# A change to a kernel

A Trainium2 kernel in raw Bass. Each change is traced through the code before it is run; then its result is given, and at the end why.

## The inputs

From the reference program:

~~~python
D_MODEL = 1024
BATCH = 1
SEQ = 512
DEPTH = 1
DEC_BATCH = 8
DEC_SEQ = 1
PAST_LEN = 4096
PAGE_SIZE = 128
N_HEADS_A = 4
DK_A = 128
DV_A = 256
MLSTM_CHUNK = 128
D_B = 1024
N_GROUPS_B = 4
DG_B = D_B // N_GROUPS_B
CHUNK_B = 128
D_FF = 2816
CONV_W = 3
EPS = 1e-6
P_IN = 2 * N_HEADS_A * DK_A + 2 * N_HEADS_A * DV_A + 2 * N_HEADS_A + 2 * D_B + 2 * D_MODEL
kernel_name = "hybrid_mlstm_gmlp_convffn_step"
_drawn_inputs = setup_inputs
def setup_inputs(seed: int = 0) -> dict:
    key = jax.random.key(seed)
    ks = jax.random.split(key, 24)
    nrm = jax.random.normal
    f32 = jnp.float32
    inp = {}
    inp['x_prompt'] = nrm(ks[0], (BATCH, SEQ, D_MODEL), f32)
    inp['x_sample'] = nrm(ks[1], (DEC_BATCH, DEC_SEQ, D_MODEL), f32)
    inp['state_mlstm_C'] = 0.5 * nrm(ks[2], (DEPTH, DEC_BATCH, N_HEADS_A, DV_A, DK_A), f32)
    inp['state_mlstm_n'] = 0.5 * nrm(ks[3], (DEPTH, DEC_BATCH, N_HEADS_A, DK_A), f32)
    inp['state_mlstm_m'] = nrm(ks[4], (DEPTH, DEC_BATCH, N_HEADS_A), f32)
    inp['state_ffn_conv'] = nrm(ks[5], (DEPTH, DEC_BATCH, CONV_W - 1, 2 * D_FF), f32)
    inp['w_in'] = nrm(ks[6], (DEPTH, D_MODEL, P_IN), f32) * D_MODEL ** -0.5
    inp['b_igate'] = -1.0 + 0.1 * nrm(ks[7], (DEPTH, N_HEADS_A), f32)
    inp['b_fgate'] = 3.0 + 0.1 * nrm(ks[8], (DEPTH, N_HEADS_A), f32)
    inp['g_norm1'] = 1.0 + 0.05 * nrm(ks[9], (DEPTH, D_MODEL), f32)
    inp['g_vnorm'] = 1.0 + 0.05 * nrm(ks[10], (DEPTH, D_B), f32)
    inp['w_spatial'] = 0.5 * nrm(ks[11], (DEPTH, N_GROUPS_B, CHUNK_B, CHUNK_B), f32) * CHUNK_B ** -0.5
    inp['b_spatial'] = 1.0 + 0.1 * nrm(ks[12], (DEPTH, N_GROUPS_B, CHUNK_B), f32)
    inp['w_branch_a'] = nrm(ks[13], (DEPTH, N_HEADS_A * DV_A, D_MODEL), f32) * (N_HEADS_A * DV_A) ** -0.5
    inp['w_branch_b'] = nrm(ks[14], (DEPTH, D_B, D_MODEL), f32) * D_B ** -0.5
    inp['w_out'] = nrm(ks[15], (DEPTH, D_MODEL, D_MODEL), f32) * D_MODEL ** -0.5
    inp['g_norm2'] = 1.0 + 0.05 * nrm(ks[16], (DEPTH, D_MODEL), f32)
    inp['w_up'] = nrm(ks[17], (DEPTH, D_MODEL, 2 * D_FF), f32) * D_MODEL ** -0.5
    inp['conv_w'] = nrm(ks[18], (DEPTH, CONV_W, 2 * D_FF), f32) * CONV_W ** -0.5
    inp['conv_b'] = 0.02 * nrm(ks[19], (DEPTH, 2 * D_FF), f32)
    inp['w_down'] = nrm(ks[20], (DEPTH, D_FF, D_MODEL), f32) * D_FF ** -0.5
    inp['g_final'] = 1.0 + 0.05 * nrm(ks[21], (D_MODEL,), f32)
    return inp
def setup_inputs(seed=0):
    import zlib
    import numpy as np
    out = dict(_drawn_inputs(seed))
    spreads = {}
    factors = {'conv_b': 4.364}
    for name, (base, spread) in spreads.items():
        noise = np.random.default_rng([zlib.crc32(name.encode()), seed]).standard_normal(out[name].shape)
        drawn = base * np.exp(spread * noise) if base else spread * noise
        out[name] = __import__('jax').numpy.asarray(drawn.astype(out[name].dtype))
    for name, factor in factors.items():
        out[name] = (out[name] * factor).astype(out[name].dtype)
    return out
~~~

## The kernel

This version passes the check below. Parts that the changes do not touch are left out, as marked.

~~~python
from contextlib import ExitStack
import concourse.bass as bass
from concourse import mybir
F32 = mybir.dt.float32
F32R = mybir.dt.float32r
ALU = mybir.AluOpType
ACT = mybir.ActivationFunctionType
AX_X = mybir.AxisListType.X
P = 128
D_MODEL, SEQ, NB = 1024, 512, 8
NH, DK, DV = 4, 128, 256
NG, D_FF, CONV_W = 4, 2816, 3
EPS = 1e-6
TOK = SEQ + NB
HALF = TOK // 2
KT = D_MODEL // P
# ... lines 17 to 42 left out
PLAIN = 4
HW = KT * P // 2
# ... lines 45 to 47 left out
class At:
# ... lines 49 to 52 left out
    def half(self, extra=0):
        return self.c // 2 + extra if self.i is None else self.i * (self.s // 2) + (self.c // 2 + extra)
    def plus(self, k):
        return At(self.c + k, self.i, self.s)
def hybrid_layer(nc, ins, outs):
    with ExitStack() as ctx:
# ... lines 59 to 66 left out
        def sem(name):
            return ctx.enter_context(nc.semaphore(name))
# ... lines 69 to 138 left out
        xres = at("xres", [P, KT, TOK], Q0)
# ... lines 140 to 142 left out
        wsum = at("wsum", [P, 4, HW], Q0 + 41152)
# ... lines 144 to 164 left out
        ftmp = [nc.alloc_sbuf_tensor_at(f"ftmp{t}", [P, TOK], F32, offset=ftmp_at + 2080 * t) for t in range(2)]
        rbcf = ftmp[0]
# ... lines 167 to 187 left out
        gtmp = st("gtmp", [P, 4, HALF], 0)
# ... lines 189 to 208 left out
        vs = sb("vs", [P, NB, KT])
        hs = sb("hs", [P, NB, KT])
        cq = sb("cq", [P, KT])
        srt = sb("srt", [NB, 12, NH])
        nd = sb("nd", [P, 2, 3])
        out_ps = [ctx.enter_context(nc.psum_tensor(f"out{t}", [P, 2, 512], F32)) for t in range(2)]
        trp = [ctx.enter_context(nc.psum_tensor(f"trp{t}", [P, NC, P], F32)) for t in range(2)]
        aux = ctx.enter_context(nc.psum_tensor("aux", [P, 2, 512], F32))
        scale_copy = trp[0][:, :, :].rearrange("p a b -> p (a b)")[:, 0:2 * CH]
        def gate_cols(t, part=0):
            return t[:, :].rearrange("p (k m) -> p k m", k=KT)[:, :, part * GW:(part + 1) * GW]
        class Pair:
            def __init__(self, q):
                self.q = q
                self.n = [At(S_AY + 2 * PLAIN + 4 * q + t) for t in range(4)]
                self.t0, self.t1 = self.n[0].c % 2, self.n[1].c % 2
                self.j = PLAIN + 2 * q
                self.a, self.d = (out_ps[self.t0][:, r, 0:HALF] for r in range(2))
# ... lines 227 to 233 stand in the diff
            def __init__(self, i):
                self.q = (KT - PLAIN) // 2 + i - 1
                self.i, self.j = i, 2 * i
                self.n = [At(S_DN + 6 * i + t) for t in range(6)]
                self.t0, self.t1 = self.n[0].c % 2, self.n[1].c % 2
                self.p1, self.p6 = (trp[t][:, :, :].rearrange("p a b -> p (a b)")[:, 0:HALF] for t in range(2))
                self.p5, self.p7 = (aux[:, t, 0:HALF] for t in range(2))
                r0, r1 = raw[self.t0], raw[self.t1]
                self.a11, self.a12, self.a21, self.a22 = r0[:, 0:HW], r0[:, HW:], r1[:, 0:HW], r1[:, HW:]
                self.factor = (self.a11, dsum[:, 1, :], dsum[:, 0, :], dsum[:, 2, :], self.a12, dsum[:, 3, :], self.a22)
        pairs_d = [DownPair(i) for i in (1, 2)]
        pairs_w = [Pair(q) for q in range((KT - PLAIN) // 2)]
        def vb_slot(j):
            return At(S_FIRST + j if j < 2 else S_VB + j)
        def piece(q):
            return slice(W_CUTS[q] * P, W_CUTS[q + 1] * P)
        scratch = nc.dram_tensor("scratch", (NB, ROW), F32).ap()
        maxima = nc.dram_tensor("maxima", (NH, SEQ), F32).ap()
# ... lines 252 to 276 left out
        w_loaded = [sem(f"w_loaded{t}") for t in range(2)]
        w_hi = sem("w_hi")
        w_lo = sem("w_lo")
        done = sem("slots_done")
        evac = [sem(f"bank_emptied{t}") for t in range(2)]
# ... lines 282 to 308 left out
        s_bc = [sem(f"row_loaded{t}") for t in range(4)]
        s_scal = sem("sample_scalars_loaded")
        s_cl = [sem(f"C_loaded{t}") for t in range(4)]
        s_cs = [sem(f"C_stored{t}") for t in range(4)]
        s_nst = sem("n_sample_stored")
        s_tq = sem("C_times_q")
        s_kv = sem("kv_products")
        s_cn = sem("C_updated")
        s_stg = sem("unit_staged")
        s_num = sem("unit_numerator")
        s_unit = sem("unit_products_done")
        s_st = sem("state_ready")
        s_rd = sem("unit_denominator")
        s_ht = sem("unit_transposed")
        s_p = sem("ha_product")
        s_hah = sem("ha_hi")
        s_hal = sem("ha_lo")
        s_ms = sem("merged_sum")
        s_mh = sem("merged_hi")
        s_m = sem("merged_lo")
        s_xres = sem("residual_loaded")
        s_bt = sem("x_combinations")
        s_th = sem("x_combinations_hi")
        s_tl = sem("x_combinations_lo")
        s_sw = sem("weight_sums")
        s_ch = sem("factor_hi")
        s_pl = sem("factor_lo")
        s_pd = sem("products_done")
        s_pc = sem("product_copied")
        s_u2 = sem("first_product_sum")
        s_c2 = sem("second_gate_sums")
        s_gs = sem("gate_sigmoids")
        s_dr = sem("down_products_read")
        s_dc = sem("down_product_copied")
        s_nh = sem("branch_half_hi")
        s_nl = sem("branch_half_lo")
        s_x1 = sem("x1_ready")
        s_x2h = sem("x2_hi")
        s_x2 = sem("x2_lo")
        s_acc = sem("norm2_sums")
        s_ss2 = sem("norm2_broadcast")
        s_std2 = sem("norm2_std")
# ... lines 351 to 379 left out
        def evacuated(eng, n):
            eng.wait_ge(evac[n.c % 2], n.half(2))
        block = ctx.enter_context(nc.Block())
        @block.sync
        def _(sp):
            def load(n, src, width=KT * P):
                p = n.c % 2
                if n.c >= 2:
                    sp.wait_ge(w_lo, n(-1))
                sp.dma_start(raw[p][:, 0:width], src).then_inc(w_loaded[p], 16)
            def load_slots(first, last):
                with sp.Fori(0, (last - first) // 2) as i:
# ... lines 392 to 396 left out
            wp = ins["w_slots"]
            def first_load(q):
                sp.dma_start(raw_pair[:, :, piece(q)], wp[1:3, :, piece(q)].rearrange("t p c -> p t c")).then_inc(s_fw[q], 16)
            def load_x(k):
                sp.dma_start(x0[:, k, :], ins["x_all"][:, k, :]).then_inc(s_x[k], 16)
            sp.dma_start(gains[:, :, :], ins["gains"]).then_inc(s_g, 16)
# ... lines 403 to 406 left out
            for t in range(2):
                sp.dma_start(raw[t][:, piece(2)], wp[1 + t][:, piece(2)]).then_inc(w_loaded[t], 16)
            for k in range(5, KT):
                load_x(k)
            sp.dma_start(gb[:, :], ins["gate_b"]).then_inc(s_const, 16)
            load(At(S_GATE), wp[0])
            load_slots(3, S_K)
            sp.wait_ge(s_xn, KT)
            for b in range(4):
                sp.dma_start(c_ring[:, b, :, :], ins["C_state"][b]).then_inc(s_cl[b], 16)
                load(At(S_K + b), wp[S_K + b])
            load_slots(S_V, S_O)
            sp.wait_ge(s_scr, 16)
            sp.dma_start(sc[:, :, :], scratch[:, ROWB:ROW].unsqueeze(0).broadcast_to([P, NB, 4 * NH])).then_inc(s_scal, 16)
            def load_row(b):
                sp.dma_start(rows[b % 4][:, :], scratch[b:b + 1, 0:ROWB].broadcast_to([P, ROWB])).then_inc(s_bc[b % 4], 16)
            for b in range(3):
                load_row(b)
                load(At(S_O + b), wp[S_O + b])
            sp.wait_ge(tr_done, B_UNIT)
            load_row(3)
            load(At(S_O + 3), wp[S_O + 3])
            for b in range(NB):
                t = b % 4
                sp.wait_ge(s_cn, b + 2)
                sp.dma_start(outs["C_sample"][b], c_ring[:, t, :, :]).then_inc(s_cs[t], 16)
                load(At(S_O + 4 + b), wp[S_O + 4 + b])
                if b + 4 < NB:
                    load_row(b + 4)
                    sp.wait_ge(s_cs[t], 16)
                    sp.dma_start(c_ring[:, t, :, :], ins["C_state"][b + 4]).then_inc(s_cl[t], 16)
            load_slots(S_O + 4 + NB, S_AY + 2 * PLAIN)
            for pr in pairs_w:
# ... lines 440 to 447 stand in the diff
                return ins["w_dn"][j, :, DN_CUTS[q] * P:DN_CUTS[q + 1] * P]
            def down_width(q):
                return (DN_CUTS[q + 1] - DN_CUTS[q]) * P
            def load_down(i):
                for s in range(6):
                    load(At(S_DN + 6 * i + s), down_weights(2 * i + s // 3, s % 3), down_width(s % 3))
            load_down(0)
            for pr in pairs_d:
                load(pr.n[0], down_weights(pr.j, 0))
                load(pr.n[1], down_weights(pr.j + 1, 0))
                sp.wait_ge(s_pl, 7 * pr.q + 5)
                sp.dma_start(raw[pr.t0][:, 0:down_width(1)], down_weights(pr.j, 1)).then_inc(w_loaded[pr.t0], 16)
                sp.wait_ge(s_pl, 7 * pr.q + 7)
                sp.dma_start(raw[pr.t1][:, 0:down_width(2)], down_weights(pr.j, 2)).then_inc(w_loaded[pr.t1], 16)
                load(pr.n[4], down_weights(pr.j + 1, 1), down_width(1))
                load(pr.n[5], down_weights(pr.j + 1, 2), down_width(2))
            load_down(3)
            def store_y(a, j0, j1):
                sp.dma_start(outs["y"][:, j0:j1, PARTS[a]], y[:, j0:j1, PARTS[a]]).then_inc(s_yout, 16)
            sp.wait_ge(s_y, Y_DVE[0])
            store_y(0, 0, Y_DVE[0])
            sp.wait_ge(s_yp, KT - Y_DVE[0])
            store_y(0, Y_DVE[0], KT)
            for j0, j1 in ((0, 1), (1, 3), (3, 5), (5, Y_DVE[1])):
                sp.wait_ge(s_y, Y_DVE[0] + j1)
                store_y(1, j0, j1)
            sp.wait_ge(s_yout, 16 * 8)
        @block.scalar
        def _(act):
            def A(out, in_, func=ACT.Copy, **kw_):
                return act.activation(out, in_, func, **kw_)
            def split(n, width=KT * P):
                p = n.c % 2
                act.wait_ge(w_loaded[p], n.half(1) * 16)
                if n.c >= 2:
                    act.wait_ge(done, n())
                A(whi[p][:, 0:width], raw[p][:, 0:width]).then_inc(w_hi, 1)
            def ready(n):
                act.wait_ge(done, n(2))
            def apart():
                act.wait_ge(done, 1)
# ... lines 489 to 496 left out
            for k in range(3):
                act.dma_start(x0[:, k, :], ins["x_all"][:, k, :]).then_inc(s_x[k], 16)
            act.wait_ge(s_init, 1)
            table_of_sqrt()
            def first_hi(t, q):
                if q < 2:
                    act.wait_ge(s_fw[q], 16)
                else:
                    act.wait_ge(w_loaded[t], 16)
# ... lines 506 to 513 left out
            for k in range(KT):
                if k == 4:
                    act.wait_ge(w_loaded[0], 32)
                    act.wait_ge(done, At(S_GATE)())
                    A(gate_cols(whi[0]), gate_cols(raw[0])).then_inc(w_hi, 1)
                    A(both(ftmp[0][:, :]), out2(At(S_FIRST))).then_inc(evac[0], 1)
# ... lines 520 to 522 left out
            A(both(ftmp[1][:, :]), out2(At(S_FIRST + 1))).then_inc(evac[1], 1)
# ... lines 524 to 528 left out
            A(both(ghi[:, :]), out_ps[0][0:32 + NH, :, 0:HALF]).then_inc(evac[0], 1)
# ... lines 530 to 532 left out
            def vb_gelu(j):
# ... lines 534 to 537 left out
                A(gvs[:, j, :], ftmp[j % 2][:, SEQ:TOK], ACT.Gelu_apprx_tanh)
                act.drain()
                A(ftmp[j % 2][:, :], ftmp[j % 2][:, :], ACT.Gelu_apprx_tanh).then_inc(s_vbg, 1)
# ... lines 541 to 557 left out
            def q_step(j):
# ... lines 559 to 561 left out
                A(both(qT[:, j, :]), out2(n)).then_inc(evac[n.c % 2], 1)
# ... lines 563 to 569 left out
            def u_step(i, t, first=False):
# ... lines 571 to 580 left out
                A(both(ftmp[t][:, :]), out2(n), ACT.Gelu_apprx_tanh).then_inc(evac[n.c % 2], 1)
                apart()
                act.wait_ge(s_hbp, i * 2 + (t + 1))
                A(hbh[:, j, 0:SEQ], ftmp[t][:, 0:SEQ]).then_inc(s_hbh, 1)
            for t in range(2):
                u_step(0, t, True)
            with act.Fori(1, 4) as i:
# ... lines 588 to 605 left out
            for h in range(NH):
# ... lines 607 to 616 left out
                A(both(ftmp[h % 2][:, :]), out2(n), scale=DK ** -0.5).then_inc(evac[n.c % 2], 1)
# ... lines 618 to 622 left out
            def v_step(i, t, first=False):
# ... lines 624 to 633 left out
                A(both(ftmp[t][:, :]), out2(n)).then_inc(evac[n.c % 2], 1)
# ... lines 635 to 641 left out
            with act.Fori(1, 4) as i:
# ... lines 643 to 645 left out
            def o_step(i, t):
# ... lines 647 to 657 left out
                A(both(so[:, b, :]), out2(n), ACT.Sigmoid).then_inc(evac[n.c % 2], 1)
            with act.Fori(0, 2) as i:
# ... lines 660 to 663 left out
            with act.Fori(0, NC) as c:
                for t in range(4):
# ... lines 666 to 669 left out
                    split(n.plus(2))
                    if t % 2 == 0:
                        ready(n)
                        if t == 0:
                            act.wait_ge(s_hal, 1)
                        A(both(ftmp[t // 2][:, :]), out2(n), ACT.Sigmoid).then_inc(evac[n.c % 2], 1)
                    apart()
                    act.wait_ge(s_p, c * 4 + (t + 2))
                    A(hah[:, 2 * t:2 * t + 2, bass.ds(c * P, P)], so[:, 2 * t:2 * t + 2, bass.ds(c * P, P)])\
                        .then_inc(s_hah, 1)
            def merged_hi(j):
                act.wait_ge(s_ms, j + 1)
                A(mh[:, j, :], merged[:, j, :]).then_inc(s_mh, 1)
            def x_combination_hi(r):
                act.wait_ge(s_bt, r + 1)
                A(th[:, r, :, :], tf[:, r, :, :]).then_inc(s_th, 1)
            def factor_hi(pr, f):
                A(pr.place(whi, f), pr.factor[f]).then_inc(s_ch, 1)
            def first_factors_hi(pr):
# ... lines 689 to 700 stand in the diff
                last = i == PLAIN - 1
                if last:
                    first_factors_hi(pairs_w[0])
                else:
                    split(n.plus(2))
                ready(n)
                A(both(ftmp[0][:, :]), out2(n), ACT.Sigmoid).then_inc(evac[n.c % 2], 1)
                if i == 1:
                    x_combination_hi(0)
                    x_combination_hi(1)
                if last:
                    next_factors_hi(pairs_w[0])
                else:
                    split(n.plus(3))
                merged_hi(i)
                if i == 1:
                    x_combination_hi(2)
                    x_combination_hi(3)
            def ay_pair(pr):
                q, (n0, n1, n2, n3) = pr.q, pr.n
                act.wait_ge(s_pd, 6 * q + 1)
                A(gtmp[:, 0, :], pr.a).then_inc(s_pc, 1)
# ... lines 723 to 743 stand in the diff
                else:
                    first_factors_hi(pairs_w[q + 1])
                merged_hi(pr.j)
                if last:
                    split(At(S_WO + 1))
                else:
                    next_factors_hi(pairs_w[q + 1])
                merged_hi(pr.j + 1)
            for i in range(PLAIN):
                ay_plain(i)
            for pr in pairs_w:
                ay_pair(pr)
            with act.Fori(0, KT // 2) as i:
                for t in range(2):
                    n = At(S_WO + t, i, 2)
                    split(n.plus(2))
                    apart()
                    act.wait_ge(s_x1, i * 2 + (t + 1))
# ... lines 762 to 783 left out
            with act.Fori(1, FT - 1) as i:
                up_step(i)
            up_step(FT - 1, last=True)
            def split_last():
                n = At(N_SLOTS - 1)
                act.wait_ge(w_loaded[n.c % 2], n.half(1) * 16)
# ... lines 790 to 802 left out
            def down_first_factors_hi(pr):
                act.wait_ge(w_loaded[pr.t0], pr.n[0].half(1) * 16)
                act.wait_ge(done, pr.n[0]())
                factor_hi(pr, 0)
                act.wait_ge(s_sw, 4 * pr.q + 4)
                factor_hi(pr, 1)
            def down_pair(pr):
                q, n = pr.q, pr.n
                act.wait_ge(done, n[1]())
                factor_hi(pr, 2)
                factor_hi(pr, 3)
                act.wait_ge(s_pd, 6 * q + 1)
                factor_hi(pr, 4)
                A(dtmp[:, 1, :], pr.p1).then_inc(s_dc, 1)
                act.wait_ge(s_pd, 6 * q + 2)
                factor_hi(pr, 5)
                dn_square(pr.j - 1)
                act.wait_ge(s_pd, 6 * q + 3)
                factor_hi(pr, 6)
                act.wait_ge(w_loaded[pr.t0], n[2].half(1) * 16)
                act.wait_ge(s_pd, 6 * q + 5)
                A(whi[pr.t0][:, 0:HW], raw[pr.t0][:, 0:HW]).then_inc(s_nh, 1)
                act.wait_ge(s_pd, 6 * q + 6)
                A(whi[pr.t0][:, HW:width(1)], raw[pr.t0][:, HW:width(1)]).then_inc(w_hi, 3)
# ... lines 827 to 882 left out
        def _(dve):
# ... lines 884 to 889 left out
            def ready(n):
                dve.wait_ge(done, n(2))
# ... lines 892 to 895 left out
            dve.memset(eps[:, :], EPS).then_inc(done, 1)
            dve.memset(mrun[:, :], 0.0).then_inc(s_init, 1)
            dve.memset(ones[:, :], 1.0).then_inc(evac[0], 1)
            dve.memset(nd[:, :, :], 0.0).then_inc(evac[1], 1)
# ... lines 900 to 936 left out
            def scaled_vb(j):
# ... lines 938 to 941 left out
                TT(both(ftmp[j % 2][:, :]), out2(n), both(rbc1[:, :]), ALU.mult).then_inc(evac[n.c % 2], 1)
            def first_scaled(t):
                evacuated(dve, At(S_FIRST + t))
                TT(ftmp[t][:, :], ftmp[t][:, :], rbc1[:, :], ALU.mult).then_inc(s_v0, 1)
# ... lines 946 to 1032 left out
            def u_step(i, t, last=False):
# ... lines 1034 to 1042 left out
                TT(ftmp[t][:, 0:SEQ], ftmp[t][:, 0:SEQ], trp[t][:, :, :].rearrange("p c t -> p (c t)"), ALU.mult)\
# ... lines 1044 to 1047 left out
                TT(hbl[:, j, 0:SEQ], ftmp[t][:, 0:SEQ], hbh[:, j, 0:SEQ].bitcast(F32), ALU.subtract).then_inc(s_hbl, 1)
# ... lines 1049 to 1132 left out
            with dve.Fori(2, 4) as i:
# ... lines 1134 to 1152 left out
            with dve.Fori(0, 2) as i:
# ... lines 1154 to 1165 left out
            with dve.Fori(0, NC) as c:
                for t in range(4):
# ... lines 1168 to 1182 left out
                    if t % 2 == 1:
# ... lines 1184 to 1187 left out
                        TT(both(merged[:, c * 2 + t // 2, :]), both(ftmp[t // 2][:, :]), out2(n), ALU.mult)\
                            .then_inc(evac[n.c % 2], 1)
# ... lines 1190 to 1198 left out
                dve.wait_ge(s_th, r + 1)
                TT(tl[:, r, :, :], tf[:, r, :, :], th[:, r, :, :].bitcast(F32), ALU.subtract).then_inc(s_tl, 1)
            def branch_gated(n, j, g):
                ready(n)
                TT(both(ftmp[g][:, :]), both(ftmp[g][:, :]), out2(n), ALU.mult).then_inc(evac[n.c % 2], 1)
                dve.drain()
                TT(merged[:, j, :], merged[:, j, :], ftmp[g][:, :], ALU.add).then_inc(s_ms, 1)
            def merged_low(j):
                dve.wait_ge(s_mh, j + 1)
                TT(ml[:, j, :], merged[:, j, :], mh[:, j, :].bitcast(F32), ALU.subtract).then_inc(s_m, 1)
            def factor_low(pr, f):
                dve.wait_ge(s_ch, 7 * pr.q + f + 1)
                TT(pr.place(wlo, f), pr.factor[f], pr.place(whi, f).bitcast(F32), ALU.subtract).then_inc(s_pl, 1)
            def weight_sums(pr):
                for n in pr.n[0:2]:
                    dve.wait_ge(w_loaded[n.c % 2], n.half(1) * 16)
                TT(wsum[:, 0, :], pr.a21, pr.a22, ALU.add).then_inc(s_sw, 1)
                dve.drain()
                TT(wsum[:, 1, :], wsum[:, 0, :], pr.a11, ALU.subtract).then_inc(s_sw, 1)
# ... lines 1218 to 1230 stand in the diff
                    x_sum(0, 0, 0)
                    x_sum(1, 0, 1)
                    x_sum(2, KT // 2, 1)
                if i == 1:
                    dve.drain()
                    x_difference(2, 2, 0)
                    dve.drain()
                    x_difference(3, 3, 2)
                if i == 2:
                    x_combination_low(2)
                    x_combination_low(3)
                evacuated(dve, n.plus(-1))
                branch_gated(n, i, 0)
# ... lines 1244 to 1249 stand in the diff
                if i == 0:
                    x_sum(3, KT // 2, 0)
                    dve.drain()
                    x_difference(0, 1, 0)
                    x_difference(1, 2, 1)
                if i == 1:
                    x_combination_low(0)
                    x_combination_low(1)
            def ay_pair(pr):
# ... lines 1259 to 1309 stand in the diff
                    ready(n)
                    TT(both(x1[:, j, :]), out2(n), both(xres[:, j, :]), ALU.add).then_inc(evac[n.c % 2], 1)
                    dve.drain()
                    dve.nop().then_inc(s_x1, 1)
                    low(n.plus(2))
# ... lines 1315 to 1320 stand in the diff
            def up_step(i, first=False, last=False):
                for t in range(2):
                    n = At(S_UP + t, i, 2)
                    f = i * 2 + t
                    if first and t == 0:
                        dve.memset(up[0][:, 0:2], 0.0)
                        dve.memset(up[1][:, 0:2], 0.0)
                        dve.wait_ge(s_std2, 1)
                        dve.reciprocal(rbc2[:, :], rbc2[:, :])
                        low(n.plus(2))
                        dve.drain()
                    ready(n)
                    if not first:
                        dve.wait_ge(s_nc, i * 2 + (t - 1))
                    TT(both(up[t][:, 2:2 + TOK]), out2(n), both(rbc2[:, :]), ALU.mult).then_inc(evac[n.c % 2], 1)
                    dve.drain()
                    dve.nop().then_inc(s_up, 1)
                    if t == 0 and not first:
# ... lines 1339 to 1352 left out
            with dve.Fori(1, FT - 1) as i:
# ... lines 1354 to 1362 left out
            def dn_sum(n, j):
                ready(n)
                bank = (S_DN + j) % 2
                TT(both(x1[:, j, :]), out_ps[bank][:, :, 0:HALF], both(x1[:, j, :]), ALU.add).then_inc(evac[bank], 1)
# ... lines 1367 to 1380 left out
            def down_weight_sums(pr):
                dve.wait_ge(s_nc, 2 * FT)
                for n in pr.n[0:2]:
                    dve.wait_ge(w_loaded[n.c % 2], n.half(1) * 16)
                TT(dsum[:, 0, :], pr.a21, pr.a22, ALU.add).then_inc(s_sw, 1)
                dve.drain()
                TT(dsum[:, 1, :], dsum[:, 0, :], pr.a11, ALU.subtract).then_inc(s_sw, 1)
                TT(dsum[:, 2, :], pr.a11, pr.a21, ALU.subtract).then_inc(s_sw, 1)
                dve.drain()
                TT(dsum[:, 3, :], pr.a12, dsum[:, 1, :], ALU.subtract).then_inc(s_sw, 1)
            def down_first_factors_low(pr):
                down_weight_sums(pr)
                factor_low(pr, 0)
                factor_low(pr, 1)
            def down_pair(pr):
                q, n, j = pr.q, pr.n, pr.j
                part = lambda t, h: x1[:, j + t, h * HALF:(h + 1) * HALF]
                factor_low(pr, 2)
                factor_low(pr, 3)
                factor_low(pr, 4)
                dn_sum(n[0].plus(-1), j - 1)
                dn_squares(j - 1)
                factor_low(pr, 5)
                factor_low(pr, 6)
                dve.wait_ge(s_dc, pr.i)
                dve.wait_ge(s_pd, 6 * q + 4)
# ... lines 1407 to 1412 left out
                TT(wlo[pr.t0][:, 0:HW], raw[pr.t0][:, 0:HW], whi[pr.t0][:, 0:HW].bitcast(F32), ALU.subtract).then_inc(s_nl, 1)
# ... lines 1414 to 1417 left out
                TT(wlo[pr.t0][:, HW:width(1)], raw[pr.t0][:, HW:width(1)], whi[pr.t0][:, HW:width(1)].bitcast(F32), ALU.subtract)\
# ... lines 1419 to 1489 left out
        def _(pool):
# ... lines 1491 to 1500 left out
            pool.wait_ge(done, At(S_VB + 2)(2))
# ... lines 1502 to 1504 left out
            pool.dma_start(ws[:, :, :], ins["w_sT"]).then_inc(s_ws, 16)
            pool.dma_start(gvrow[:, :], ins["g_vrow"].broadcast_to([P, D_MODEL])).then_inc(s_cp, 16)
            pool.dma_start(bs[:, :, :].rearrange("p g t -> p (g t)"), ins["b_s"].broadcast_to([P, NG * P])).then_inc(s_cp, 16)
            pool.dma_start(w00[:, :], ins["w_s00"].broadcast_to([P, NG])).then_inc(s_cp, 16)
# ... lines 1509 to 1511 left out
            def squares(jt, t):
                pool.wait_ge(tre[t], jt.half(2))
# ... lines 1514 to 1518 left out
            with pool.Fori(0, 3) as i:
# ... lines 1520 to 1535 left out
            pool.dma_start(n_s[:, :], ins["n_state"]).then_inc(s_ss, 16)
            pool.dma_start(srt[:, 2, :], ins["m_state"]).then_inc(s_ss, 16)
# ... lines 1538 to 1552 left out
                    pool.wait_ge(s_cn, b)
                pair = lambda a: a.rearrange("p (h a) k -> p h a k", h=NH)
                pool.tensor_tensor(pair(tq[b % 2][:, :, :]), pair(c_ring[:, t, :, :]),
                                   rows[t][:, 512:1024].rearrange("p (h k) -> p h k", h=NH).unsqueeze(2)
                                   .broadcast_to([P, NH, 2, DK]), ALU.mult).then_inc(s_tq, 1)
            pool.wait_ge(s_cn, NB)
            def stage_unit(c, t, first=False):
                if not (first and t < 2):
                    pool.wait_ge(s_unit, c * 4 + (t - 1))
                span = bass.ds(c * P, P) if not isinstance(c, int) else slice(c * P, (c + 1) * P)
                pool.tensor_copy(sds[t % 2][:, :], sd[:, t, c, :])
                pool.tensor_copy(qs[t % 2][:, :], qT[:, t, span])
                pool.tensor_tensor(kw[t % 2][:, :], k_tok[:, c, t, :], wlast[:, c, t:t + 1].broadcast_to([P, P]), ALU.mult)\
                    .then_inc(s_stg, 1)
            for t in range(4):
                stage_unit(0, t, True)
            with pool.Fori(1, NC) as c:
                for t in range(4):
                    stage_unit(c, t)
# ... lines 1572 to 1578 stand in the diff
            pool.wait_ge(s_ffl, 32)
            pool.dma_start(outs["conv_old"], cst[:, :, 1, :]).then_inc(s_out, 16)
            wb = lambda k: cwb[:, :, k:k + 1].broadcast_to([P, 2 * FT, NB])
            pool.tensor_tensor(sconv[:, :, :], cst[:, :, 0, :], wb(0), ALU.mult)
            pool.tensor_tensor(sct[:, :, :], cst[:, :, 1, :], wb(1), ALU.mult)
            pool.drain()
            pool.tensor_tensor(sconv[:, :, :], sconv[:, :, :], wb(3), ALU.add)
            pool.drain()
            pool.tensor_tensor(sconv[:, :, :], sconv[:, :, :], sct[:, :, :], ALU.add).then_inc(s_scv, 1)
            pool.memset(acc[:, :], 0.0)
            pool.drain()
            for j in range(KT):
                pool.wait_ge(s_x1, j + 1)
                pool.tensor_tensor(sqa[:, :], x1[:, j, :], x1[:, j, :], ALU.mult)
                pool.drain()
                pool.tensor_tensor(acc[:, :], acc[:, :], sqa[:, :], ALU.add)
                pool.drain()
            pool.nop().then_inc(s_acc, 1)
            with pool.Fori(0, FT) as i:
# ... lines 1598 to 1611 left out
        def _(pe):
            def MM(*a, **k):
                return pe.matmul(*a, **k)
            def tile(n, hi, lo, k0=0, nk=KT, bank=None, use=None, start=True, stop=True, mid=None, mid_at=3, each=None, end=None):
                p = n.c % 2
                pe.wait_ge(w_lo, n(1))
                if start:
                    pe.wait_ge(evac[p if bank is None else bank], n.half(1) if use is None else use)
# ... lines 1620 to 1631 left out
                m.then_inc(done, 1)
                if end is not None:
                    end()
            def transposes(b, evn, vb=None):
# ... lines 1636 to 1639 left out
                pe.wait_ge(tre[b.c % 2], b.half(1))
                for c in range(NC):
                    m = pe.transpose(trp[b.c % 2][:, c, :], ftmp[b.c % 2][:, c * P:(c + 1) * P], ident[:, :])
# ... lines 1643 to 1650 left out
            pe.wait_ge(evac[0], 1)
            for _ in range(WARM):
                MM(aux[:, 0, 0:P], ones[:, :], ones[:, :], start=True, stop=True)
            def first_pair():
# ... lines 1655 to 1664 left out
                for t in range(2):
                    pe.wait_ge(evac[t], 1)
# ... lines 1667 to 1677 left out
                for t in range(2):
# ... lines 1679 to 1683 left out
                    m.then_inc(done, 1)
            def gate_tile():
                pe.wait_ge(w_lo, At(S_GATE)(1))
                pe.wait_ge(evac[0], At(S_GATE).half(1))
# ... lines 1688 to 1694 left out
                m.then_inc(done, 1)
# ... lines 1696 to 1709 left out
            def spatial(i, t):
                b = At(B_SP + t, i, 2)
                pe.wait_ge(s_vst, i * 2 + (t + 1))
                pe.wait_ge(tre[t], b.half(1))
# ... lines 1714 to 1726 left out
            with pe.Fori(1, 4) as i:
# ... lines 1728 to 1730 left out
            def k_side(h):
# ... lines 1732 to 1736 left out
                for c in range(NC):
                    s = slice(c * P, (c + 1) * P)
                    MM(aux[:, 0, s], ftmp[h % 2][:, s], qT[:, h, s], start=True, stop=True)
# ... lines 1740 to 1750 left out
            with pe.Fori(1, 4) as i:
# ... lines 1752 to 1756 left out
            with pe.Fori(1, 4) as i:
                for t in range(2):
                    tile(At(S_O + t, i, 2), xh, xl)
            def unit_products(c, t, first=False):
                b = At(B_UNIT + t, c, 4)
                pe.wait_ge(s_stg, c * 4 + (t + 1))
                pe.wait_ge(tre[t % 2], b.half(1))
# ... lines 1764 to 1769 left out
            def unit_transposes(c, t):
                b = At(B_UNIT + t, c, 4)
                pe.wait_ge(tre[t % 2], b.half(2))
# ... lines 1773 to 1782 left out
            with pe.Fori(1, NC) as c:
                for t in range(4):
                    by_tile(c, t)
            with pe.Fori(0, PLAIN) as i:
                tile(At(S_AY, i, 2), xh, xl)
                pe.wait_ge(s_hal, NC * NH + 1)
                tile(At(S_AY + 1, i, 2), hah, hal)
            def product(pr, f, o, x_hi, x_lo, last=True):
                pe.wait_ge(s_pl, 7 * pr.q + f + 1)
                wh, wl = pr.place(whi, f), pr.place(wlo, f)
                for k in range(KT // 2):
                    w = slice(k * P, (k + 1) * P)
                    MM(o, wh[:, w], x_hi[:, k, :], start=k == 0, stop=False)
                    MM(o, wh[:, w], x_lo[:, k, :], start=False, stop=False)
                    m = MM(o, wl[:, w], x_hi[:, k, :], start=False, stop=k == KT // 2 - 1 and last)
                return m
            def x_quarter(k, h):
                part = (slice(None), slice(k * KT // 2, (k + 1) * KT // 2), slice(h * HALF, (h + 1) * HALF))
                return xh[part], xl[part]
            def x_combination(r):
                return th[:, r, :, :], tl[:, r, :, :]
            def gate_pair(pr):
# ... lines 1805 to 1821 stand in the diff
                pe.wait_ge(evac[pr.t0], n.half(1))
                for k in range(KT):
                    if k == KT // 2:
                        pe.wait_ge(w_lo, n(1))
                    w = slice(k * P, (k + 1) * P)
                    for wt, x in ((whi[pr.t0], hah), (whi[pr.t0], hal), (wlo[pr.t0], hah)):
                        for a in range(2):
                            m = MM(out_ps[pr.t0][:, a, 0:HALF], wt[:, w], x[:, k, a * HALF:(a + 1) * HALF],
                                   start=k == 0 and wt is whi[pr.t0] and x is hah, stop=k == KT - 1 and wt is wlo[pr.t0])
                m.then_inc(done, 1)
            for pr in pairs_w:
                gate_pair(pr)
                branch_tile(pr)
                tile(pr.n[3], hah, hal)
            tile(At(S_WO), mh, ml, each=s_m)
            tile(At(S_WO + 1), mh, ml)
            with pe.Fori(1, 4) as i:
                for t in range(2):
# ... lines 1840 to 1847 left out
            with pe.Fori(1, FT) as i:
                for t in range(2):
                    tile(At(S_UP + t, i, 2), x2h, x2l)
            def dn_pair(i, first=False, count=6):
                for s in range(count):
# ... lines 1853 to 1857 left out
                    tile(n, acth, actl, k0=DN_CUTS[q], nk=DN_CUTS[q + 1] - DN_CUTS[q], bank=bank,
                         use=At(S_DN + t, i, 2).half(1), start=q == 0, stop=q == 2)
# ... lines 1860 to 1862 left out
            def last_tile():
                c = N_SLOTS - 3
                bank = (S_DN + 1) % 2
                pe.wait_ge(evac[bank], At(S_DN + 1, 3, 2).half(1))
# ... lines 1867 to 1892 left out
            def down_pair(pr):
# ... lines 1894 to 1897 left out
                product(pr, 0, pr.p1, *down_quarter(0, 0)).then_inc(s_pd, 1)
                pe.wait_ge(s_tl, 8)
                product(pr, 1, pr.p6, *down_combination(2)).then_inc(s_pd, 1)
                product(pr, 2, pr.p5, *down_combination(0)).then_inc(s_pd, 1)
                product(pr, 3, pr.p7, *down_combination(1)).then_inc(s_pd, 1)
                pe.wait_ge(evac[S_DN % 2], At(S_DN + pr.j).half(1))
                product(pr, 4, banks[0][:, 0, 0:HALF], *down_quarter(1, 0), last=False).then_inc(s_pd, 1)
                product(pr, 5, banks[0][:, 1, 0:HALF], *down_quarter(1, 1), last=False).then_inc(s_pd, 1)
                pe.wait_ge(evac[(S_DN + 1) % 2], At(S_DN + pr.j + 1).half(1))
                product(pr, 6, banks[1][:, 0, 0:HALF], *down_combination(3), last=False).then_inc(done, 2)
                for s in range(2, 6):
# ... lines 1909 to 1921 left out
                    m.then_inc(done, 1)
# ... lines 1923 to 1948 left out
def kernel(**inputs):
# ... lines 1950 to 1973 left out
    x_all = np.concatenate([a["x_prompt"][0], a["x_sample"][:, 0]], axis=0).T.reshape(KT, P, TOK)
# ... lines 1975 to 1978 left out
    arrays = {
        "w_slots": np.stack(slots), "w_dn": w_dn, "x_all": x_all.transpose(1, 0, 2),
# ... lines 1981 to 1989 left out
    feed, ins, outs = {}, {}, {}
    for name, v in arrays.items():
        v = np.ascontiguousarray(v)
        feed[f"in_{name}"] = v
        ins[name] = nc.dram_tensor(f"in_{name}", v.shape, mybir.dt.from_np(v.dtype), kind="ExternalInput").ap()
    for name, shape in _OUTS.items():
        outs[name] = nc.dram_tensor(f"out_{name}", shape, F32, kind="ExternalOutput").ap()
    hybrid_layer(nc, ins, outs)
# ... lines 1998 to 2012 left out
~~~

## The check

Each version is built for the chip and then run in the instruction-level simulator with its race detector on. The run must end, and the outputs must be finite and agree with the reference within bounds. A version can fail by a data race, a semaphore race, a deadlock, NaN or inf, wrong values, a read of memory that it has not written, or a refusal by the build. The simulator fills memory that was never written with NaN and refuses most reads of bytes that still belong to an earlier tile.

## Change 1, to the kernel above

~~~diff
--- before.py
+++ after.py
@@ -227,7 +227,7 @@
                 self.b, self.c = (out_ps[self.t1][:, r, 0:HALF] for r in range(2))
                 r0, r1 = raw[self.t0], raw[self.t1]
                 self.a11, self.a12, self.a21, self.a22 = r0[:, 0:HW], r0[:, HW:], r1[:, 0:HW], r1[:, HW:]
-                self.factor = (self.a11, self.a22, self.a12, wsum[:, 1, :], wsum[:, 0, :], wsum[:, 2, :], wsum[:, 3, :])
+                self.factor = (self.a11, self.a12, wsum[:, 3, :], wsum[:, 1, :], wsum[:, 0, :], wsum[:, 2, :], self.a22)
             def place(self, w, f):
                 return w[self.t0 if f % 4 < 2 else self.t1][:, (f % 2) * HW:(f % 2 + 1) * HW]
         class DownPair(Pair):
@@ -440,8 +440,9 @@
                 n0, n1, n2, n3 = pr.n
                 load(n0, wp[n0.c])
                 load(n1, wp[n0.c + 2])
-                sp.wait_ge(s_pl, 7 * pr.q + 3)
+                sp.wait_ge(s_sw, 4 * pr.q + 4)
                 sp.dma_start(raw[pr.t0][:, :], wp[n0.c + 1]).then_inc(w_loaded[pr.t0], 16)
+                sp.wait_ge(s_pl, 7 * pr.q + 7)
                 sp.dma_start(raw[pr.t1][:, :], wp[n0.c + 3]).then_inc(w_loaded[pr.t1], 16)
             load_slots(S_WO, S_DN)
             def down_weights(j, q):
@@ -689,12 +690,11 @@
                 act.wait_ge(w_loaded[pr.t0], pr.n[0].half(1) * 16)
                 act.wait_ge(done, pr.n[0]())
                 factor_hi(pr, 0)
-                act.wait_ge(w_loaded[pr.t1], pr.n[1].half(1) * 16)
                 factor_hi(pr, 1)
             def next_factors_hi(pr):
                 act.wait_ge(done, pr.n[1]())
+                act.wait_ge(s_sw, 4 * pr.q + 4)
                 factor_hi(pr, 2)
-                act.wait_ge(s_sw, 4 * pr.q + 4)
                 factor_hi(pr, 3)
             def ay_plain(i):
                 n = At(S_AY + 2 * i)
@@ -723,21 +723,21 @@
                 factor_hi(pr, 4)
                 act.wait_ge(s_pd, 6 * q + 2)
                 factor_hi(pr, 5)
-                act.wait_ge(s_pd, 6 * q + 3)
-                factor_hi(pr, 6)
                 act.wait_ge(s_c2, 2 * q + 1)
                 A(ftmp[0][:, 0:HALF], ftmp[0][:, 0:HALF], ACT.Sigmoid).then_inc(s_gs, 1)
+                act.wait_ge(s_pd, 6 * q + 3)
+                act.wait_ge(w_loaded[pr.t1], n1.half(1) * 16)
+                factor_hi(pr, 6)
+                act.wait_ge(w_loaded[pr.t0], n2.half(1) * 16)
                 act.wait_ge(s_pd, 6 * q + 5)
-                A(gtmp[:, 1, :], pr.c).then_inc(s_pc, 1)
-                act.wait_ge(w_loaded[pr.t0], n2.half(1) * 16)
                 A(whi[pr.t0][:, 0:HW], raw[pr.t0][:, 0:HW]).then_inc(s_nh, 1)
+                act.wait_ge(s_c2, 2 * q + 2)
+                A(ftmp[0][:, HALF:TOK], ftmp[0][:, HALF:TOK], ACT.Sigmoid).then_inc(s_gs, 1)
                 act.wait_ge(s_pd, 6 * q + 6)
                 A(whi[pr.t0][:, HW:], raw[pr.t0][:, HW:]).then_inc(w_hi, 3)
-                act.wait_ge(s_c2, 2 * q + 2)
-                A(ftmp[1][:, :], ftmp[1][:, :], ACT.Sigmoid).then_inc(s_gs, 1)
                 split(n3)
                 evacuated(act, n1)
-                A(ftmp[0][:, HALF:TOK], ftmp[0][:, HALF:TOK], ACT.Sigmoid).then_inc(s_gs, 1)
+                A(ftmp[1][:, :], ftmp[1][:, :], ACT.Sigmoid).then_inc(s_gs, 1)
                 last = pr is pairs_w[-1]
                 if last:
                     split(At(S_WO))
@@ -1218,13 +1218,17 @@
                 TT(wsum[:, 2, :], pr.a11, pr.a21, ALU.subtract).then_inc(s_sw, 1)
                 dve.drain()
                 TT(wsum[:, 3, :], pr.a12, wsum[:, 1, :], ALU.subtract).then_inc(s_sw, 1)
+            def first_gate_sum(pr):
+                dve.wait_ge(s_pc, pr.q + 1)
+                dve.wait_ge(s_pd, 6 * pr.q + 2)
+                TT(ftmp[0][:, 0:HALF], gtmp[:, 0, :], pr.d, ALU.add).then_inc(s_c2, 1)
             def ay_plain(i):
                 n = At(S_AY + 1 + 2 * i)
                 last = i == PLAIN - 1
                 if last:
-                    weight_sums(pairs_w[0])
                     factor_low(pairs_w[0], 0)
                     factor_low(pairs_w[0], 1)
+                    weight_sums(pairs_w[0])
                 else:
                     low(n.plus(1))
                 if i == 0:
@@ -1244,6 +1248,7 @@
                 if last:
                     factor_low(pairs_w[0], 2)
                     factor_low(pairs_w[0], 3)
+                    first_gate_sum(pairs_w[0])
                 else:
                     low(n.plus(2))
                 merged_low(i)
@@ -1259,51 +1264,49 @@
                 q, (n0, n1, n2, n3) = pr.q, pr.n
                 factor_low(pr, 4)
                 factor_low(pr, 5)
-                dve.wait_ge(s_pc, 2 * q + 1)
-                dve.wait_ge(s_pd, 6 * q + 3)
-                TT(ftmp[0][:, 0:HALF], gtmp[:, 0, :], pr.a, ALU.add).then_inc(s_c2, 1)
                 factor_low(pr, 6)
                 dve.wait_ge(s_pd, 6 * q + 4)
                 TT(gtmp[:, 2, :], gtmp[:, 0, :], pr.b, ALU.add).then_inc(s_u2, 1)
-                dve.wait_ge(s_pc, 2 * q + 2)
-                dve.drain()
-                TT(gtmp[:, 3, :], gtmp[:, 2, :], gtmp[:, 1, :], ALU.add)
+                dve.drain()
+                TT(gtmp[:, 1, :], gtmp[:, 2, :], pr.c, ALU.add)
+                dve.wait_ge(s_pd, 6 * q + 5)
+                dve.drain()
+                TT(ftmp[0][:, HALF:TOK], gtmp[:, 1, :], pr.a, ALU.add).then_inc(s_c2, 1)
                 dve.wait_ge(s_nh, q + 1)
                 TT(wlo[pr.t0][:, 0:HW], raw[pr.t0][:, 0:HW], whi[pr.t0][:, 0:HW].bitcast(F32), ALU.subtract).then_inc(s_nl, 1)
                 dve.wait_ge(s_pd, 6 * q + 6)
-                TT(gtmp[:, 2, :], gtmp[:, 2, :], pr.b, ALU.add)
-                dve.drain()
-                TT(ftmp[1][:, 0:HALF], gtmp[:, 2, :], pr.d, ALU.add).then_inc(evac[pr.t0], 1)
-                TT(ftmp[1][:, HALF:TOK], gtmp[:, 2, :], gtmp[:, 1, :], ALU.add).then_inc(s_c2, 1)
+                TT(gtmp[:, 2, :], gtmp[:, 2, :], pr.d, ALU.add)
+                dve.drain()
+                TT(ftmp[1][:, HALF:TOK], gtmp[:, 2, :], pr.a, ALU.add).then_inc(evac[pr.t0], 1)
                 dve.wait_ge(w_hi, n2(1))
                 TT(wlo[pr.t0][:, HW:], raw[pr.t0][:, HW:], whi[pr.t0][:, HW:].bitcast(F32), ALU.subtract).then_inc(w_lo, 3)
                 ready(n1)
-                TT(ftmp[0][:, HALF:TOK], gtmp[:, 3, :], pr.c, ALU.add).then_inc(evac[pr.t1], 1)
+                TT(ftmp[1][:, 0:HALF], gtmp[:, 2, :], pr.b, ALU.add).then_inc(evac[pr.t1], 1)
                 low(n3)
                 last = pr is pairs_w[-1]
-                dve.wait_ge(s_gs, 3 * q + 3)
+                dve.wait_ge(s_gs, 3 * q + 2)
                 branch_gated(n2, pr.j, 0)
                 if last:
                     low(At(S_WO))
                     merged_low(pr.j)
                 else:
+                    factor_low(pairs_w[q + 1], 0)
+                    factor_low(pairs_w[q + 1], 1)
                     weight_sums(pairs_w[q + 1])
-                    factor_low(pairs_w[q + 1], 0)
                     merged_low(pr.j)
-                    factor_low(pairs_w[q + 1], 1)
                 branch_gated(n3, pr.j + 1, 1)
                 if last:
                     low(At(S_WO + 1))
                 else:
                     factor_low(pairs_w[q + 1], 2)
                     factor_low(pairs_w[q + 1], 3)
+                    first_gate_sum(pairs_w[q + 1])
                 merged_low(pr.j + 1)
             for i in range(PLAIN):
                 ay_plain(i)
             for pr in pairs_w:
                 ay_pair(pr)
-            dve.wait_ge(s_xres, 16)
-            with dve.Fori(0, KT // 2) as i:
+            def wo_step(i):
                 for t in range(2):
                     n = At(S_WO + t, i, 2)
                     j = i * 2 + t
@@ -1315,6 +1318,11 @@
                     dve.wait_ge(s_x2h, i * 2 + (t + 1))
                     STT(x2l[:, j, :], x1[:, j, :], gains[:, 2, bass.ds(j, 1)], x2h[:, j, :].bitcast(F32),
                         ALU.mult, ALU.subtract).then_inc(s_x2, 1)
+            dve.wait_ge(s_xres, 16)
+            wo_step(0)
+            dve.wait_ge(s_xres, 32)
+            with dve.Fori(1, KT // 2) as i:
+                wo_step(i)
             def hidden_low(i):
                 dve.wait_ge(s_ah, i + 1)
                 TT(actl[:, i, :], silu[:, :], acth[:, i, :].bitcast(F32), ALU.subtract).then_inc(s_al, 1)
@@ -1572,7 +1580,9 @@
             pool.wait_ge(s_st, NC * NH + 1)
             pool.dma_start(outs["state"], state[:, :, :]).then_inc(s_out, 16)
             pool.wait_ge(done, pairs_w[-1].n[1](2))
-            pool.dma_start(xres[:, :, :], ins["x_all"]).then_inc(s_xres, 16)
+            pool.dma_start(xres[:, 0:2, :], ins["x_all"][:, 0:2, :]).then_inc(s_xres, 16)
+            pool.wait_ge(done, pairs_w[-1].n[3](2))
+            pool.dma_start(xres[:, 2:KT, :], ins["x_all"][:, 2:KT, :]).then_inc(s_xres, 16)
             pool.wait_ge(done, S_WO + 1)
             pool.dma_start(cst[:, :, :, :], ins["conv_state"]).then_inc(s_ffl, 16)
             pool.dma_start(cwb[:, :, :], ins["conv_wb"]).then_inc(s_ffl, 16)
@@ -1805,17 +1815,17 @@
                 q, (n0, n1, n2, n3) = pr.q, pr.n
                 pe.wait_ge(evac[pr.t0], n0.half(1))
                 product(pr, 0, pr.a, *x_quarter(0, 0)).then_inc(s_pd, 1)
+                product(pr, 1, pr.d, *x_quarter(1, 0)).then_inc(s_pd, 1)
+                pe.wait_ge(evac[pr.t1], n1.half(1))
+                product(pr, 2, pr.c, *x_quarter(1, 1)).then_inc(s_pd, 1)
                 pe.wait_ge(s_tl, 4)
-                product(pr, 1, pr.d, *x_combination(3)).then_inc(s_pd, 1)
-                pe.wait_ge(s_pc, 2 * q + 1)
-                product(pr, 2, pr.a, *x_quarter(1, 0)).then_inc(s_pd, 1)
-                pe.wait_ge(evac[pr.t1], n1.half(1))
                 product(pr, 3, pr.b, *x_combination(2)).then_inc(s_pd, 1)
-                product(pr, 4, pr.c, *x_combination(0)).then_inc(s_pd, 1)
+                pe.wait_ge(s_pc, q + 1)
+                product(pr, 4, pr.a, *x_combination(0)).then_inc(s_pd, 1)
+                pe.wait_ge(s_c2, 2 * q + 1)
+                product(pr, 5, pr.d, *x_combination(1)).then_inc(s_pd, 1)
                 pe.wait_ge(s_u2, q + 1)
-                product(pr, 5, pr.b, *x_combination(1)).then_inc(s_pd, 1)
-                pe.wait_ge(s_pc, 2 * q + 2)
-                product(pr, 6, pr.c, *x_quarter(1, 1)).then_inc(done, 2)
+                product(pr, 6, pr.b, *x_combination(3)).then_inc(done, 2)
             def branch_tile(pr):
                 n = pr.n[2]
                 pe.wait_ge(s_nl, pr.q + 1)
~~~

### Trace

1. Hunks in order.
 - `Pair.factor`: seven left factors permuted; `place` unchanged.
 - SP: n2's load into `raw[t0]` waits `s_sw >= 4q+4`; n3's load into `raw[t1]` waits `s_pl >= 7q+7`.
 - ACT `first_factors_hi`/`next_factors_hi`: the `w_loaded[t1]` wait leaves, the `s_sw` wait moves ahead of factor 2.
 - ACT `ay_pair`: the `gtmp[:, 1]` copy goes, sigmoids reordered, `s_pc` becomes one per pair.
 - DVE: `first_gate_sum` is new; `weight_sums` follows factors 0 and 1; the sums use other banks; `s_gs` wait is `3q+2`.
 - DVE `wo_step`: trip 0 peeled, waits `s_xres` 16, then 32.
 - Pool: the `xres` load is split into two DMAs on `s_xres`.
 - PE `gate_pair`: products reordered over out_ps banks a, d, c, b.

2. Do factors still meet their right operands? Formerly a22 met `x_combination(3)`, a12 met quarter (1,0), wsum3 met quarter (1,1), and wsum1/0/2 met combinations 2/0/1. Now f1 is a12 with (1,0), f2 is wsum3 with (1,1), f3 to f5 are wsum1/0/2 with 2/0/1, and f6 is a22 with 3. The products are the same.

3. Do the sums agree? Old results were P1+P(a12); U2=P1+P(wsum1); U2+P(wsum0)+P(wsum3); U3=U2+P(wsum2); U3+P(a22); U3+P(wsum0). New: `gtmp0 + pr.d` is the first; `gtmp0 + pr.b` is U2; `gtmp1 = gtmp2 + pr.c` then `+ pr.a` adds wsum3 and wsum0; `gtmp2 + pr.d` is U3; `+ pr.a` gives the upper half of ftmp[1] and `+ pr.b` (a22) the lower half. All match.

4. Is `raw[t0]` overwritten early? Its readers are factors 0 and 1 and `weight_sums`. DVE does factor_low 0 and 1, each after `s_ch`, then the sums, with `dve.drain()` before the fourth `s_sw`. For q=0 the wait is 4, for q=1 it is 8. `raw[t1]` is last read by factor 6, and `s_pl >= 7q+7` is exactly that. Both close.

5. Weight halves: f0/f4 share t0 low, f1/f5 t0 high, f2/f6 t1 low, f3 t1 high. ACT waits `s_pd` 6q+1, 6q+2 and 6q+3 before factors 4, 5 and 6, and 6q+5, 6q+6 before the n2 halves, so each earlier product is finished.

6. PSUM reuse. Bank a is rewritten by product 4 after `s_pc >= q+1`, its copy. Bank d is rewritten by product 5 after `s_c2 >= 2q+1`, the read in `first_gate_sum`. Bank b is rewritten by product 6 after `s_u2`. Bank c is written once, and read after `s_pd >= 6q+4`. The branch tile waits `evac[t0]`, raised by the last read of a, after a drain behind the read of d. n3 waits `evac[t1]`, raised by the last read of b. The PE writes b while DVE reads a and d, which are separate 2 KiB rows of another tensor. These close.

7. Can the new order deadlock at q=0? DVE factor_low 0, 1 and the sums need ACT's first factors (done >= n0, slot n0-2) and both loads. ACT's next factors wait `s_sw` 4, already met. `first_gate_sum` waits `s_pc` 1 and `s_pd` 2; ACT gets there after `merged_hi(3)`, whose `s_ms` 4 came from `branch_gated` earlier on DVE. PE products 0 and 1 need only `s_pl` 2 and evacuated n0. ACT's `s_c2 >= 1` follows. DVE's `s_c2` 2 precedes its wait for `s_nh`, and ACT raises `s_nh` before waiting for 2. At q=1 the same chain holds with `s_pc` 2, `s_sw` 8, `s_c2` 3 and 4. No cycle.

8. `s_gs >= 3q+2` covers both halves of ftmp[0]. Who orders the ftmp[1] sigmoid before `branch_gated(n3, pr.j + 1, 1)`? `merged_low(pr.j)` lies between on DVE, and waits `s_mh`, which ACT's `merged_hi(pr.j)` raises behind that sigmoid. ACT is strict FIFO per the Trainium skill's PSUM page, and the printed `ay_pair` keeps sigmoid before `merged_hi`. This closes as far as FIFO order carries completion, on which the two ftmp[1] writes of the old code also relied for DVE.

9. `xres` split. Pool issues `xres[:, 0:2, :]` after `done >= n1(2)` with `s_xres` +16, then waits `done >= n3(2)` and issues `xres[:, 2:KT, :]`, also +16 on `s_xres`. DVE runs `dve.wait_ge(s_xres, 16)`, then `wo_step(0)`, which reads `xres[:, 0]` and `xres[:, 1]`. Formerly one DMA made all 16 counts, so 16 meant landed.

10. Is the second DMA held until the first has landed? The only wait between them is on `done`, raised by the PE's matmuls. The branch tile and n3 do not read xres, and nothing before the DVE wait observes `s_xres`. So the first DMA's completion is unordered with the second's issue.

11. Does the DVE pass its wait before the second issue? DVE reaches it after `branch_gated(n3, ...)`, whose `ready(n3)` is the same threshold `done >= n3(2)` that frees Pool. Both DMAs can thus be in flight at the wait. The Trainium skill's DMA page says 16 engines each post +1 independently, and that two DMAs in flight on one semaphore can satisfy an intermediate threshold with a mix, the earlier one still not landed. Eight counts from each would let `wo_step(0)` read stale xres. Being on the same Pool queue gives no order there. The wait for 32 is sound, as it needs all counts.

12. Is this done elsewhere in the printed code? Rings use one semaphore per slot (`s_cl`, `s_bc`, `s_cs`), and `load` waits `w_lo` for consumption before reusing `w_loaded`. `s_yout` is waited for at its total. None of these excuses a wait for 16 of 32.

13. Remaining: `wo_step(0)` with an integer i uses j 0 and 1, and `bass.ds(j, 1)` takes an integer; the loop continues from 1. The second DMA starts later than before, so its bytes are no less free.

14. The Strassen reordering holds in values, banks and waits. The ambiguous `s_xres >= 16` wait is the one fault. Simulated timing would probably land the first DMA long before, so values would be right, but the ordering is missing on every schedule and a race detector over semaphores should report that different increments can meet the wait. The forecast is a semaphore race, with a pass possible if the simulator treats one Pool queue as in order.

Verdict before the run: it fails with a semaphore race (chance of passing: 27 in 100).

### Result

The version failed with a semaphore race.

~~~text
SemaphoreRace: DVE (I-2731) waits for semaphore $197 residual_loaded >= 16, which can be met by Pool (I-3453) (incremented it to 16) and also by Pool (I-3455) (incremented it to 32): on hardware the wait may pass after either.
~~~

## Trying a fix

Steps 9 to 11 found this fault: $197 is `s_xres`, I-2731 the DVE wait for 16, and I-3453 and I-3455 the two Pool loads. A repair must order the second load's increments after the first's sixteen; a Pool wait does so without another semaphore.

~~~diff
--- before.py
+++ after.py
@@ -1583,4 +1583,5 @@
             pool.dma_start(xres[:, 0:2, :], ins["x_all"][:, 0:2, :]).then_inc(s_xres, 16)
             pool.wait_ge(done, pairs_w[-1].n[3](2))
+            pool.wait_ge(s_xres, 16)
             pool.dma_start(xres[:, 2:KT, :], ins["x_all"][:, 2:KT, :]).then_inc(s_xres, 16)
             pool.wait_ge(done, S_WO + 1)
~~~

Pool now issues the second load only after all 16 counts of the first, so `s_xres >= 16` on DVE can mean only that `xres[:, 0:2, :]` has landed, and 32 means both. The first load depends on nothing behind the new wait, so no cycle arises. The remaining risk is a hidden fault in the reordered products, such as the `ftmp[1]` sigmoid ordered only through `s_mh`; the printed waits appear to cover them. Chance of passing: 87 in 100.

The patched version passed the check.

The run confirms that the added `pool.wait_ge(s_xres, 16)` cures the fault; the patched version was not run on a chip. It gives up the overlap of the two loads, and no hunk was tested alone. The "must" in the try is too strong: order after DVE's wait, or a semaphore of its own for the second load, would also do. The forecast's "ordered only through `s_mh`" is false: in the first pair `factor_low(pairs_w[q + 1], 0)` also waits for `s_ch`, and in the last pair `low(At(S_WO))` also waits for `w_hi`, both raised behind that sigmoid.

## Why change 1 failed

Where a wait counts a DMA's increment, an increment that it does not count is safe only when ordered after that wait or after the increments that it counted. The race report rests on this rule, and the Trainium skill's page on DMA gives the reason: DMAs in flight on one semaphore can fill a count together. Before the change one DMA raised `s_xres`, so 16 was its full total.

A chip can compute wrong values: that page reports stale partitions on trn2 from this pattern, and here `wo_step(0)` could add stale `xres`. This was not run on a chip.

The trace in hindsight. Step 11 decided it, with step 10. The result confirms step 14's forecast, and the patched version, which differs only in one Pool wait, shows that the check accepts the other hunks together. Step 7's "already met" for `s_sw` 4 is not guaranteed: ACT can reach that wait before DVE has made the fourth sum. The sums need none of the factors behind the wait, so no deadlock follows. Step 7's "ACT gets there after `merged_hi(3)`" and step 8's order of sigmoid before `merged_hi` are borne out by printed lines. Step 12's "at its total" for `s_yout` rests on lines left out: the printed stores raise it by 16 * 6, and the wait is for 16 * 8.

To carry over. When two DMAs raise one semaphore, as after a load is split, check that a wait for part of the semaphore's total cannot be met while both are in flight; a count that compute raises on another semaphore between the issues, as `done` here, does not order them unless it is raised by work that itself waited for the first load to land.
